# A change to a kernel

A Trainium2 kernel in raw Bass. Each change is traced through the code before it is run; then its result is given, and at the end why.

## The inputs

From the reference program:

~~~python
D_MODEL = 1024
BATCH = 1
SEQ = 256
DEPTH = 2
GRID_W = 64
CTX_LEN = 256
BLOCK = 128
WINDOW = 128
ROPE_THETA = 10000.0
A_HQ = 8
A_HKV = 2
A_HD = 64
B_H = 4
B_HD = 64
B_VD = 2 * B_HD
C_HQ = 8
C_HKV = 2
C_HD = 128
N_EXPERTS = 16
N_GROUPS = 4
EXPERTS_PER_GROUP = N_EXPERTS // N_GROUPS
TOP_K = 2
D_EXPERT = 512
N_EVEN = (DEPTH + 1) // 2
N_ODD = DEPTH // 2
ALPHA = (2 * DEPTH) ** 0.25
BETA = (8 * DEPTH) ** -0.25
LN_EPS = 1e-5
QK_EPS = 1e-6
SUBLN_EPS = 1e-5
EVEN_SPLITS = (A_HQ * A_HD, A_HKV * A_HD, A_HKV * A_HD, B_H * 2 * B_HD, B_H * 2 * B_HD, B_H * B_VD)
EVEN_IN = sum(EVEN_SPLITS)
EVEN_OUT = A_HQ * A_HD + B_H * B_VD
ODD_SPLITS = (C_HQ * C_HD, C_HKV * C_HD, C_HKV * C_HD)
ODD_IN = sum(ODD_SPLITS)
ODD_OUT = C_HQ * C_HD
DEPTH_2 = 4
N_MIXERS = 3
N_META = 16
NORM_EPS = 1e-6
FOX_HEADS = 16
FOX_HEAD_DIM = D_MODEL // FOX_HEADS
FOX_Q_BLOCK = 128
FOX_IN = 4 * D_MODEL + FOX_HEADS
GLA_HEADS = 4
GLA_DK = D_MODEL // 2 // GLA_HEADS
GLA_GATE_RANK = 16
def setup_inputs(seed=0):
    out = dict(first_inputs(seed))
    for name, value in second_inputs(seed + 1).items():
        if name != "x":
            out[name + "_2"] = value
    return out
def setup_inputs(seed=0):
    import zlib
    import numpy as np
    out = dict(_drawn_inputs(seed))
    spreads = {}
    factors = {'sink_logits': 8.0,
     'lam_k1': 8.0,
     'lam_q2': 5.041,
     'lam_k2': 6.836,
     'subln_g': 5.642,
     'q_norm_g': 8.0,
     'k_norm_g': 8.0,
     'fox_q_gain_2': 8.0,
     'fox_k_gain_2': 8.0,
     'gla_o_gain_2': 4.885,
     'gdn_o_gain_2': 7.314}
    for name, (base, spread) in spreads.items():
        noise = np.random.default_rng([zlib.crc32(name.encode()), seed]).standard_normal(out[name].shape)
        drawn = base * np.exp(spread * noise) if base else spread * noise
        out[name] = jnp.asarray(drawn.astype(out[name].dtype))
    for name, factor in factors.items():
        out[name] = (out[name] * factor).astype(out[name].dtype)
    return out
~~~

## The kernel

This version passes the check below. Parts that the changes do not touch are left out, as marked.

~~~python
from contextlib import ExitStack
import numpy as np
import concourse.bass as bass
from concourse import mybir
F32 = mybir.dt.float32
F32R = mybir.dt.float32r
U32 = mybir.dt.uint32
ACT = mybir.ActivationFunctionType
ALU = mybir.AluOpType
AX_X = mybir.AxisListType.X
P = 128
D = 1024
KC = D // P
# ... lines 14 to 20 left out
LN_EPS, QK_EPS, SUBLN_EPS, NORM_EPS = 1e-5, 1e-6, 1e-5, 1e-6
# ... lines 22 to 25 left out
T2 = META + SEQ
# ... lines 27 to 29 left out
TILES2 = [(0, META), (META, 128), (META + 128, 128)]
# ... lines 31 to 34 left out
WIDE = 256
# ... lines 36 to 46 left out
SMALL_AT = {}
_at = 0
for _name, _cols in SMALL_COLS:
    SMALL_AT[_name] = (_at, _cols)
# ... lines 51 to 55 left out
    rows = np.stack([token + 0 * np.arange(2), token + T1 * np.arange(2)], -1)
# ... lines 57 to 102 left out
    def __init__(self, sem, numbers):
        self.sem, self.numbers, self.n = sem, numbers, 0
    def mark(self, *name):
        self.n += 1
        self.numbers[name] = self.n
        return 1
    def at(self, *name):
        return self.numbers.get(name, 1)
# ... lines 111 to 116 left out
        self.X = self.sbuf("X", [P, KC, T1])
# ... lines 118 to 124 left out
        self.small = self.sbuf("small", [P, SMALL])
# ... lines 126 to 132 left out
            self.room = scope.enter_context(nc.sbuf_tensor("room", [P, self.room_size], F32))
# ... lines 134 to 154 left out
        self.rs_rows = self.stat[:].rearrange("p a t -> p (a t)")[:, 3 * T2:3 * T2 + 4]
        self.ps = ctx.enter_context(nc.psum_tensor("ps", [P, 8, 512], F32))
# ... lines 157 to 190 left out
    def s(self, name, rows=P):
        at, n = SMALL_AT[name]
        return self.small[0:rows, at:at + n]
    def carve(self, sizes, reserve=0):
        at, out = 0, {}
# ... lines 196 to 211 left out
    def in_place(self, view, T):
        at = view.offset - self.room[:].offset
        n = view.shape[2]
        return [self.room_part[:, at + k * n + T.start:at + k * n + T.stop] for k in range(KC)]
# ... lines 216 to 219 left out
        g0 = self.position
# ... lines 221 to 240 left out
def columns(w, c0):
    return w[:, c0:c0 + WIDE].rearrange("(k p) m -> p k m", p=P)
class StageCount:
    def __init__(self, count, stage):
        self.count, self.stage = count, stage
    def mark(self, *name):
        return self.count.mark(self.stage, *name)
    def at(self, *name):
        return self.count.at(self.stage, *name)
class Stage:
    def __init__(self, core):
        self.c = core
        core.uid += 1
        kind = type(self).__name__
        self.pe, self.act, self.dve = (StageCount(core.count(f"{kind}_{e}"), core.uid) for e in ("tensor", "scalar", "vector"))
        self.tensor_done, self.scalar_done, self.vector_done = (x.count.sem for x in (self.pe, self.act, self.dve))
# ... lines 257 to 260 left out
    def tensor(self, pe):
        pass
    def scalar(self, act):
        pass
    def vector(self, dve):
        pass
# ... lines 267 to 273 left out
    SIDE = 4
    BANKS = (4, 5, 7)
    TURNED = 6
    def __init__(self, core, first, n, at=None):
        self.c, self.first, self.n = core, first, n
        self.g0 = core.plan([1] * n)
        self.f0 = core.finished - n
        self.m0, self.b0 = first, core.mod_batches
        core.mod_batches += 1
        if at is None:
            at = core.room_size - 4 * WIDE
        self.rows = core.room[:, at:at + 4 * WIDE].rearrange("p (j m) -> p j m", j=4)
        self.pick = core.room[:, at - 2:at]
# ... lines 287 to 315 left out
    def tensor(self, pe, step, steps):
        for s in self.share(step, steps):
            self.product(pe, s)
            if s > 0:
                self.turn(pe, s - 1)
        if step == steps - 1:
            self.turn(pe, self.n - 1)
    def scalar(self, act, step, steps):
        c = self.c
        for s in self.share(step, steps):
            act.wait_ge(c.mm_done, self.f0 + s + 1)
            if s >= 4:
                act.wait_ge(c.mod_turned, self.m0 + s - 3)
            act.activation(self.rows[:, s % 4, :], self.out(s), ACT.Copy).then_inc(c.mod_moved, 1)
# ... lines 330 to 333 left out
        dve.tensor_reduce(self.pick, c.s("ident").rearrange("p (g s) -> p s g", g=self.SIDE)[:, 0:2, :], AX_X, ALU.add)\
# ... lines 335 to 339 left out
        ps = c.ps[:, self.TURNED, 0:4 * self.n].rearrange("p (c s) -> p c s", s=2)
        for st in range(2):
            ins = dve.tensor_tensor(c.MOD[:, lo:hi, st], ps[:, :, st], c.s("b_mod")[:, lo:hi], ALU.add)
        ins.then_inc(done.count.sem, done.mark("bias"))
        dve.wait_ge(done.count.sem, done.at("bias"))
        for scale in (8, 32, 56, 80):
# ... lines 346 to 348 left out
                   .then_inc(done.count.sem, done.mark("scale"))
class Modulation(Stage):
    def __init__(self, core):
        super().__init__(core)
        self.slots = ModSlots(core, 0, 8, at=2)
# ... lines 354 to 358 left out
    def scalar(self, act):
        c = self.c
        act.wait_ge(c.small_in, 16)
        act.activation(c.s("cond"), c.s("cond"), ACT.Silu).then_inc(self.scalar_done, self.act.mark("cond"))
        self.slots.scalar(act, 0, 1)
    def tensor(self, pe):
        pe.wait_ge(self.scalar_done, self.act.at("cond"))
        self.slots.tensor(pe, 0, 1)
# ... lines 367 to 372 left out
        for layer, w in enumerate((fox[:, 0], gla, gdn, fox[:, 1])):
# ... lines 374 to 380 left out
        self.src, self.sources, self.items = src, sources, items
        self.parts = parts
        self.t0 = min(it[4] for it in items)
# ... lines 384 to 387 left out
        self.g0 = core.plan([sum(1 for it in items if it[0] == s) for s in range(len(sources))])
# ... lines 389 to 392 left out
        _, kind, lo, n, t0, tn, _ = self.items[i]
        rows, cols = (n, tn) if kind == "feature" else (tn, n)
# ... lines 395 to 400 left out
        for i, (s, kind, lo, n, t0, tn, _) in enumerate(self.items):
# ... lines 402 to 454 left out
def move_to(dst, scale=1.0):
# ... lines 456 to 459 left out
def feature_items(dst, slots, t0, tn, scale=1.0, first=0):
# ... lines 461 to 468 left out
        for t, (t0, tn) in enumerate(tiles):
# ... lines 470 to 472 left out
    def __init__(self, core, chunks, hd, tmp, mods):
        super().__init__(core)
        self.chunks, self.hd, self.tmp, self.mods = chunks, hd, tmp, mods
    def tensor(self, pe):
        c = self.c
        for i, x in enumerate(self.chunks):
            if i >= 4:
                pe.wait_ge(self.vector_done, self.dve.at("sin", i - 4))
            pe.matmul(c.ps[:, i % 4, 0:SEQ], c.s(f"rot{self.hd}"), x, start=True, stop=True).then_inc(self.tensor_done, self.pe.mark(i))
            self.mods.tensor(pe, i, len(self.chunks))
    def scalar(self, act):
        for i in range(len(self.chunks)):
            self.mods.scalar(act, i, len(self.chunks))
# ... lines 486 to 496 left out
            dve.tensor_tensor(x, x, t, ALU.add).then_inc(self.vector_done, self.dve.mark("sum", i))
        self.mods.finish(dve, self.dve)
class HeadNorm(Stage):
    def __init__(self, core, items, eps, sq, rs, after=1.0, halves=None, mods=None):
        super().__init__(core)
        self.mods = mods
        self.after = after
        self.items, self.sq, self.rs = items, sq, rs
        at = min(range(len(EPS)), key=lambda j: abs(EPS[j] * after * after / eps - 1.0))
        self.eps = core.s("eps")[:, at:at + 1]
        self.width = max(len(it[0]) for it in items)
        self.halves = halves
# ... lines 509 to 542 left out
        for i, (chunks, tn, _, _, gains, factor) in enumerate(self.items):
# ... lines 544 to 559 left out
class Attention(Stage):
    def __init__(self, core, items, p, s, pT, cols):
        super().__init__(core)
        self.items, self.p, self.sb, self.pT, self.cols = items, p, s, pT, cols
# ... lines 564 to 569 left out
        ident = c.s("ident")
# ... lines 571 to 589 left out
                tr.then_inc(self.tensor_done, self.pe.mark("turned", i))
# ... lines 591 to 623 left out
                                ins = dve.tensor_scalar(dst[:, covered:lo], src[:, covered:lo], it["scale"],
                                                        0.0 if qbias is None else qbias, ALU.mult, ALU.add)
# ... lines 626 to 668 left out
    def scalar(self, act):
        c, N = self.c, len(self.items)
        for step in range(N + 3):
            if step < N:
                i, it = step, self.items[step]
                R, K = it["rows"], it["keys"]
# ... lines 675 to 678 left out
                        act.wait_ge(self.tensor_done, self.pe.at("turned", i - 2))
# ... lines 680 to 687 left out
                act.wait_ge(self.tensor_done, self.pe.at("turned", i))
# ... lines 689 to 700 left out
    def __init__(self, core, layer, which, streams, nxt, shift_to=None, mods=None):
        super().__init__(core)
        self.mods = mods
        self.layer, self.which, self.streams, self.nxt, self.shift_to = layer, which, streams, nxt, shift_to
        self.t0 = streams[0][1]
        self.tn = 256 * len(streams)
# ... lines 707 to 717 left out
        col = self.layer * 16 + self.which * 8
# ... lines 719 to 734 left out
        mm.then_inc(self.tensor_done, self.pe.mark("sum"))
# ... lines 736 to 754 left out
        dve.wait_ge(self.tensor_done, self.pe.at("sum"))
# ... lines 756 to 777 left out
    def __init__(self, core, layer, t0, tn, m):
        super().__init__(core)
        self.layer, self.t0, self.tn, self.nt, self.m = layer, t0, tn, tn // P, m
# ... lines 781 to 787 left out
        mm.then_inc(self.tensor_done, self.pe.mark("logits"))
# ... lines 789 to 812 left out
        tr.then_inc(self.tensor_done, self.pe.mark("turned"))
    def scalar(self, act):
        c = self.c
        act.wait_ge(self.tensor_done, self.pe.at("logits"))
# ... lines 817 to 826 left out
        act.wait_ge(self.tensor_done, self.pe.at("turned"))
        rows = self.m["rows"][0:16, 0:self.tn]
# ... lines 829 to 841 left out
        bias = c.s("b_router").unsqueeze(1).to_broadcast([P, nt, 16])
# ... lines 843 to 912 left out
class FeedForward(Stage):
    def __init__(self, core, t0, tn, groups, gate, up, down, gates=0):
        super().__init__(core)
        self.t0, self.tn, self.N = t0, tn, groups
        self.src = {"G": gate, "U": up, "D": down}
        self.gates = gates
        self.R = (groups - 2) // 2
        self.M0 = core.finished
        self.g0 = core.plan([2, 2] + [2, 2, 8] * (groups - 1) + [8])
        self.L0 = core.splits
        core.splits += 2 * 3 * groups
        self.s0, self.a0, self.q0 = core.silus, core.gates, core.muls
# ... lines 925 to 949 left out
    def at(v, i, per_round):
        return v if i is None else v + i * per_round
# ... lines 952 to 977 left out
    def tensor(self, pe):
        c, tn = self.c, self.tn
        Hh, Hl = c.HS
        Ah, Al = c.AS
        X = slice(0, tn)
# ... lines 983 to 986 left out
        def wide(kind, n, i=None):
            wh, wl = split_slot(kind, n, i, KC)
            for u in range(2):
# ... lines 990 to 995 left out
                M = slice(u * P, (u + 1) * P)
# ... lines 997 to 1003 left out
        def down(n, i=None):
            wh, wl = split_slot("D", n, i, 2)
            pe.wait_ge(c.gated_done, self.at(self.a0 + 2 * n + 2, i, 4))
            for j in range(KC):
                pe.wait_ge(c.add_done, self.at(self.d0 + 8 * n + j - 3, i, 16))
                out = c.ps[:, 4 + j % 4, 0:tn]
                M = slice(j * P, (j + 1) * P)
# ... lines 1011 to 1029 left out
        c, tn = self.c, self.tn
# ... lines 1031 to 1080 left out
        c, tn = self.c, self.tn
# ... lines 1082 to 1113 left out
        def add(n, js, i=None):
# ... lines 1115 to 1148 left out
class Experts(FeedForward):
# ... lines 1150 to 1153 left out
        self.layer = gates - 1
# ... lines 1155 to 1194 left out
    def tensor(self, pe):
        self.either(pe, "pe", super().tensor, self.gathered_tensor)
    def scalar(self, act):
        self.either(act, "act", super().scalar, self.gathered_scalar)
    def vector(self, dve):
        self.either(dve, "dve", super().vector, self.gathered_vector)
# ... lines 1201 to 1226 left out
        at = self.at
        C = CAPACITY
# ... lines 1229 to 1247 left out
        def rows(e, half, i=None):
# ... lines 1249 to 1311 left out
        c, N, nt, at = self.c, self.N, self.nt, self.at
        C = CAPACITY
# ... lines 1314 to 1386 left out
    def gathered_vector(self, dve):
        c, N, nt, at = self.c, self.N, self.nt, self.at
        C = CAPACITY
# ... lines 1390 to 1442 left out
        for t in range(nt):
            dve.wait_ge(self.outputs_in[t], 32)
            first, second = (c.token_out[:, j, t, :] for j in range(2))
            dve.tensor_tensor(first, first, second, ALU.add).then_inc(self.picks_added, 1)
class Move:
    def __init__(self, engine, fn, then=None):
        self.engine, self.fn, self.then = engine, fn, then
class Normed(Stage):
    ROOT_BANK = 4
    def normed(self, gain, T, parts, sq, ready):
        self.gain, self.T, self.tn, self.parts, self.sq, self.ready = gain, T, T.stop - T.start, parts, sq, ready
# ... lines 1454 to 1483 left out
class Stream:
# ... lines 1485 to 1497 left out
    def upper(self, act, s):
# ... lines 1499 to 1501 left out
        for half in range(2):
            W = slice(half * SLOT // 2, (half + 1) * SLOT // 2)
            act.activation(self.slot_parts(s)[0][:, W], c.ring[:, g % SLOTS, W], ACT.Copy).then_inc(c.hi_done, 1)
# ... lines 1505 to 1516 left out
    def moved(self, i):
        engine = self.items[i][6].engine
        return (self.vector_done, self.dve.at("moved", i)) if engine == "vector" else (self.scalar_done, self.act.at("moved", i))
    def product(self, pe, i, first_chunk):
        c = self.c
        s, kind, lo, n, t0, tn, _ = self.items[i]
        if i >= 4:
            pe.wait_ge(*self.moved(i - 4))
# ... lines 1525 to 1535 left out
    def move_scalar(self, act, i):
        move = self.items[i][6]
        if move.engine == "scalar":
            act.wait_ge(self.c.mm_done, self.f0 + i + 1)
            move.fn(act, self.out(i)).then_inc(self.scalar_done, self.act.mark("moved", i))
        elif move.then:
            act.wait_ge(self.vector_done, self.dve.at("moved", i))
# ... lines 1543 to 1546 left out
    def move_vector(self, dve, i):
        move = self.items[i][6]
        if move.engine == "vector":
            dve.wait_ge(self.c.mm_done, self.f0 + i + 1)
            move.fn(dve, self.out(i)).then_inc(self.vector_done, self.dve.mark("moved", i))
# ... lines 1552 to 1554 left out
class NormProject(Stream, Normed):
    def __init__(self, core, gain, sources, items, sq, behind=None, zero=()):
        Stage.__init__(self, core)
        self.stream(core, sources, items)
        self.normed(gain, slice(0, T2), core.x_parts, sq, behind and behind.added)
        self.behind, self.zero = behind, zero
        self.flows = behind is not None
        if behind:
            behind.next = self
        self.zeroed = core.count("zeroed")
    def lower_ahead(self, dve, half):
        self.lower(dve, 0, (half,))
    def tensor(self, pe):
        c = self.c
        for i in range(len(self.items)):
            self.product(pe, i, 0)
            if i == 0:
                self.root_tensor(pe)
            if i == 3:
                pe.wait_ge(self.vector_done, self.dve.at("root"))
# ... lines 1575 to 1580 stand in the diff
    def scalar(self, act):
        c = self.c
# ... lines 1583 to 1597 stand in the diff
        self.split_vector(dve)
        self.lower(dve, 1)
        self.lower(dve, 2)
# ... lines 1601 to 1606 stand in the diff
            for n, x in enumerate(self.zero):
# ... lines 1608 to 1613 stand in the diff
        T = slice(first, T2)
        items = [(s, "feature", m * P, P, first, T2 - first,
                  Move("vector", self.adder(2 * s + m, T))) for s in range(4) for m in range(2)]
        self.stream(core, sources, items)
        self.src, self.factor, self.T, self.first = [src[:, k, T] for k in range(KC)], factor, T, first
        self.parts = [[core.h_flat[:, k * T2:k * T2 + T2 - first] for k in range(KC)], core.in_place(src, T)]
        self.next = None
    def adder(self, k, T):
        return lambda dve, ps: dve.tensor_tensor(self.c.X[:, k, T], self.c.X[:, k, T], ps, ALU.add)
    def added(self, eng, k):
        eng.wait_ge(*self.moved(k))
    def tensor(self, pe):
        for i in range(len(self.items)):
            self.product(pe, i, self.first)
# ... lines 1628 to 1630 left out
    def scalar(self, act):
        for k in range(KC):
            if self.factor is not None:
                act.wait_ge(self.vector_done, self.dve.at("times", k))
            act.activation(self.parts[0][k], self.src[k], ACT.Copy).then_inc(self.scalar_done, self.act.mark("hi", k))
        for i in range(len(self.items)):
            self.move_scalar(act, i)
# ... lines 1638 to 1655 left out
class SwiGlu(Normed):
    def __init__(self, core, gain, first, gate, up, down, behind):
        super().__init__(core)
        groups = D_FF // WIDE
        T = slice(first, T2)
        acc = core.ACC[:].rearrange("p k t -> p (k t)")
        room = core.room_part
# ... lines 1663 to 1703 left out
    def at(v, i, per_round):
        return v if i is None else v + i * per_round
# ... lines 1706 to 1731 left out
    def tensor(self, pe):
# ... lines 1733 to 1737 left out
        def wide(kind, n, i=None):
            p = self.pos(kind, n)
            wh, wl = split_slot(p, i, KC)
            for u in range(2):
# ... lines 1742 to 1747 left out
                M = slice(u * P, (u + 1) * P)
# ... lines 1749 to 1760 left out
        def down(n, i=None):
# ... lines 1762 to 1765 left out
            for j in range(KC):
                pe.wait_ge(c.add_done, self.at(self.d0 + 8 * n + j - 3, i, 16))
                out = c.ps[:, 4 + j % 4, 0:tn]
                M = slice(j * P, (j + 1) * P)
# ... lines 1770 to 1897 left out
class EvenProject(Stream, Stage):
    flows = True
    def __init__(self, core, behind, sources, items):
        super().__init__(core)
        self.behind = behind
        self.stream(core, sources, [it[:6] + (Move("scalar", it[6]),) for it in items])
        self.parts = [chunks_of(core.ACC_part), chunks_of(core.H_part)]
    def tensor(self, pe):
        for i in range(len(self.items)):
            self.product(pe, i, 0)
# ... lines 1908 to 1910 left out
    def scalar(self, act):
# ... lines 1912 to 1914 left out
        for k in range(KC):
            for st, t0 in ((0, 0), (1, CTX)):
                ins = act.activation(self.parts[0][k][:, t0:t0 + 256], c.X[:, k, t0:t0 + 256], ACT.Identity,
                                     bias=c.mod(0, 0, k, st), scale=c.mod(0, 1, k, st))
# ... lines 1919 to 1922 left out
    def vector(self, dve):
# ... lines 1924 to 1927 left out
        def modulated(k):
            for st, t0 in ((0, 0), (1, CTX)):
                ins = dve.tensor_scalar(c.H[:, k, t0:t0 + 256], c.X[:, k, t0:t0 + 256], c.mod(0, 1, k, st), c.mod(0, 0, k, st),
                                        ALU.mult, ALU.add)
            ins.then_inc(self.vector_done, self.dve.mark("h", k))
# ... lines 1933 to 1944 left out
class EvenHeads(Stage):
    def __init__(self, core, QK, KZ, KZB, lam, tmp, mods):
# ... lines 1947 to 1953 left out
        for x in (KZ, KZB):
            pairs = x.rearrange("p (a o) t -> p a o t", o=2)
            self.zero += [pairs[64:P, :, 0, :], pairs[0:64, :, 1, :]]
        self.zeroed = core.count("zeroed")
    def tensor(self, pe):
        c = self.c
        for i, j in enumerate(self.order):
            if i >= 4:
                pe.wait_ge(self.vector_done, self.dve.at("sin", i - 4))
            pe.matmul(c.ps[:, i % 4, 0:SEQ], c.s("rot64"), self.QK[:, j, CTX:T1], start=True, stop=True)\
              .then_inc(self.tensor_done, self.pe.mark(i))
            self.mods.tensor(pe, i, len(self.order))
    def scalar(self, act):
        act.wait_ge(self.vector_done, self.dve.at("lam", 1))
        act.activation(self.lam[:, 0:2], self.lam[:, 0:2], ACT.Exp).then_inc(self.scalar_done, self.act.mark("exp"))
        for i, j in enumerate(self.order):
            self.mods.scalar(act, i, len(self.order))
            if j in self.copies:
                act.wait_ge(self.vector_done, self.dve.at("sum", i))
                for dst, src in self.copies[j]:
                    act.activation(dst, src, ACT.Copy)
        act.wait_ge(self.zeroed.sem, self.zeroed.at("even", len(self.zero) - 1))
    def vector(self, dve):
# ... lines 1977 to 1982 left out
        for j in range(2):
            dve.wait_ge(self.vector_done, self.dve.at("lam product", j))
            dve.reduce_sum(self.lam[:, j:j + 1], c.stat[:, j, 0:64], AX_X).then_inc(self.vector_done, self.dve.mark("lam", j))
        for i, j in enumerate(self.order):
# ... lines 1987 to 1989 left out
            if i >= 2:
                dve.wait_ge(self.vector_done, self.dve.at("sum", i - 2))
            dve.tensor_tensor(t, c.ps[:, i % 4, 0:SEQ], c.s("sin64"), ALU.mult).then_inc(self.vector_done, self.dve.mark("sin", i))
            dve.tensor_tensor(x, x, c.s("cos64"), ALU.mult).then_inc(self.vector_done, self.dve.mark("cos", i))
            dve.wait_ge(self.vector_done, self.dve.at("cos", i))
            dve.tensor_tensor(x, x, t, ALU.add).then_inc(self.vector_done, self.dve.mark("sum", i))
        dve.wait_ge(self.scalar_done, self.act.at("exp"))
        dve.tensor_tensor(self.lam[:, 2:3], self.lam[:, 1:2], self.lam[:, 0:1], ALU.subtract)\
           .then_inc(self.vector_done, self.dve.mark("lam difference"))
        dve.wait_ge(self.vector_done, self.dve.at("lam difference"))
        dve.tensor_scalar(self.lam[:, 3:4], self.lam[:, 2:3], -LAM_INIT, None, ALU.add)
        self.mods.finish(dve, self.dve)
    def pool(self, pool):
        pool.wait_ge(self.c.stage_done, 3 * self.number)
        for n, x in enumerate(self.zero):
# ... lines 2005 to 2054 stand in the diff
        super().__init__(core)
        self.behind = behind
    def sync(self, sp):
        c = self.c
        for k in range(KC):
            self.behind.added(sp, k)
            sp.dma_start(c.dram["outT"][k * P:(k + 1) * P, :], c.X[:, k, META:T2]).then_inc(c.stored, 16)
        sp.wait_ge(c.stored, 16 * KC)
class GlaGates(Stage):
    def __init__(self, core, m):
        super().__init__(core)
        self.m = m
    def tensor(self, pe):
# ... lines 2068 to 2077 left out
    def scalar(self, act):
        c, m = self.c, self.m
        for h in range(4):
            act.wait_ge(self.tensor_done, self.pe.at("z", h))
            act.activation(m["b"][:, h, :], c.ps[:, 1 + h, 0:T2], ACT.Identity,
                                      bias=c.s("gla_ba")[:, h:h + 1]).then_inc(self.scalar_done, self.act.mark("z", h))
        act.wait_ge(self.vector_done, self.dve.at("abs"))
        act.activation(m["e"], m["e"], ACT.Exp, scale=-1.0).then_inc(self.scalar_done, self.act.mark("e"))
        act.wait_ge(self.scalar_done, self.act.at("e"))
        act.activation(m["e"], m["e"], ACT.Ln, bias=1.0).then_inc(self.scalar_done, self.act.mark("ln"))
    def vector(self, dve):
# ... lines 2089 to 2092 left out
        dve.scalar_tensor_tensor(m["e"], m["b"], -1.0, m["b"], ALU.mult, ALU.max).then_inc(self.vector_done, self.dve.mark("abs"))
        dve.memset(m["one"], 1.0).then_inc(self.vector_done, self.dve.mark("one"))
        dve.wait_ge(self.scalar_done, self.act.at("ln"))
        dve.scalar_tensor_tensor(m["g"], m["b"], 0.0, m["e"], ALU.min, ALU.subtract).then_inc(self.vector_done, self.dve.mark("g"))
# ... lines 2097 to 2101 left out
class GlaScores(Stage):
    def __init__(self, core, m):
        super().__init__(core)
        self.m = m
# ... lines 2106 to 2129 left out
    def scalar(self, act):
        c, m = self.c, self.m
        for l in range(LEVELS):
            d = self.view(m["e"], l)
            act.wait_ge(self.vector_done, self.dve.at("diff", l))
            act.activation(m["e"], m["e"], ACT.Exp, scale=-1.0 / 16.0).then_inc(self.scalar_done, self.act.mark("decay", l))
    def vector(self, dve):
# ... lines 2137 to 2139 left out
        def keep(l):
# ... lines 2141 to 2143 left out
            for t in (1, 2):
                ins = dve.copy_predicated(m["A"][:, t - 1, :, :], mask.unsqueeze(1).to_broadcast([P, 4, P]),
                                          c.ps[:, 3 * (l % 2) + t - 1, :].rearrange("p (h t) -> p h t", h=4))
            if l <= 3:
                ins = dve.copy_predicated(m["A0"][0:META, :, :],
# ... lines 2149 to 2153 left out
        for l in range(LEVELS):
# ... lines 2155 to 2158 left out
            if l <= 3:
                n = b.shape[1]
                ins = dve.tensor_tensor(e, b, b[:, :, half - 1:half].to_broadcast([P, n, 2 * half]), ALU.subtract)
            else:
                n = b.shape[2]
                for h in range(4):
                    ins = dve.tensor_tensor(e[:, h], b[:, h],
# ... lines 2166 to 2175 left out
class GlaOutput(Stage):
    def __init__(self, core, m):
        super().__init__(core)
        self.m = m
    def vector(self, dve):
# ... lines 2181 to 2189 left out
        for t in range(2):
            for h in range(4):
                dve.wait_ge(self.tensor_done, self.pe.at("kv", t, h))
                S = m["S"][:, h, :]
                if t == 0:
                    ins = dve.tensor_copy(S, c.ps[:, 4 + h % 2, 0:256])
                else:
                    dve.wait_ge(self.scalar_done, self.act.at("eb"))
                    dve.wait_ge(self.tensor_done, self.pe.at("o", t, 2 * h + 1))
                    ins = dve.scalar_tensor_tensor(S, S, m["ebl"][:, h:h + 1], c.ps[:, 4 + h % 2, 0:256],
# ... lines 2200 to 2216 left out
    def tensor(self, pe):
        c, m = self.c, self.m
        for t, (t0, tn) in enumerate(TILES2):
# ... lines 2220 to 2228 left out
            for u in range(8):
# ... lines 2230 to 2233 left out
                A = m["A0"][0:tn, h, :] if t == 0 else m["A"][0:tn, t - 1, h, :]
# ... lines 2235 to 2252 left out
    def __init__(self, core, pre, tmp):
        super().__init__(core)
        self.pre, self.tmp = pre, tmp
# ... lines 2256 to 2271 left out
    def scalar(self, act):
        c = self.c
        for i in range(24):
            act.wait_ge(self.vector_done, self.dve.at("tap", i, 3))
            act.activation(self.pre[:, i, 3:3 + T2], self.tmp[:, i % 4, :], ACT.Silu).then_inc(self.scalar_done, self.act.mark(i))
class GdnGates(Stage):
    def __init__(self, core, m):
        super().__init__(core)
        self.m = m
# ... lines 2281 to 2346 left out
class GdnChunk(Stage):
    def __init__(self, core, m, t):
        super().__init__(core)
        self.m, self.t = m, t
        self.t0, self.tn = TILES2[t]
        self.levels = (self.tn - 1).bit_length()
# ... lines 2353 to 2399 left out
    def vector(self, dve):
        c, m, t0, n = self.c, self.m, self.t0, self.tn
        T = slice(t0, t0 + n)
# ... lines 2403 to 2424 left out
        for l in range(self.levels):
# ... lines 2426 to 2428 left out
            X, XT = m["Xm"][0:n, :, 0:n], m["XT"][0:n, :, 0:n]
# ... lines 2430 to 2442 left out
    def scalar(self, act):
# ... lines 2444 to 2451 left out
        for h in range(8):
            act.activation(m["KD"][0:n, h, :], self.head(4, h, P), ACT.Copy, scale=m["bl"][0:n, h:h + 1])
            ins = act.activation(m["VB"][0:n, h, :], self.head(6, h, P), ACT.Copy, scale=m["beta"][0:n, self.t, h:h + 1])
# ... lines 2455 to 2467 left out
def first_stack(c):
# ... lines 2469 to 2473 left out
    QK, KZ, V, OT = m["QK"], m["KZ"], m["V"], m["OT"]
# ... lines 2475 to 2486 left out
    for h in range(8):
        r, g = 64 * (h % 2), h // 4
        R = slice(r, r + 64)
# ... lines 2490 to 2514 left out
    Q, K, V, OT = m["Q"], m["K"], m["V"], m["OT"]
# ... lines 2516 to 2565 left out
def normed_features(c, dst, slots, t0, tn, scale=None, then=None):
    out = []
    for j, s in enumerate(slots):
        for m in range(2):
            x = dst[:, 2 * j + m, t0:t0 + tn]
            out.append((s, "feature", m * P, P, t0, tn, by_root(c, x, t0, scale, then and then(x))))
    return out
def normed_tokens(c, dst, slots):
    out = []
    for j, s in enumerate(slots):
        for t, (t0, tn) in enumerate(TILES2):
            move = (lambda x, t, tn: lambda act, ps: act.activation(x, ps, ACT.Copy, scale=c.rs_rows[0:tn, t:t + 1]))(
                dst[0:tn, t, j * WIDE:(j + 1) * WIDE], t, tn)
            out.append((s, "token", 0, WIDE, t0, tn, Move("scalar", move)))
    return out
def in_place(func):
    return lambda x: lambda act: act.activation(x, x, func)
# ... lines 2583 to 2606 stand in the diff
        R = slice(r, r + 64)
        pair = slice((h // 2) * P, (h // 2 + 1) * P)
        for t, (t0, tn) in enumerate(TILES2):
            if t0 < first:
                continue
            keys = t0 + tn
            minus_c = (c.s("ident")[:, h:h + 1].to_broadcast([P, P]), m["CT"][:, 0:keys])
            items.append(dict(
                rows=P, keys=keys, scale=1.0, maps=[[(Q[:, h // 2, t0:t0 + P], KZ[h][:, 0:keys]), minus_c]],
                qbias=m["C"][:, t, h:h + 1], masks=[(c.s("causal")[:, 0:tn], t0, keys)],
                values=[(TILES2[b][0], P, V[:, b, pair]) for b in range(t + 1)],
                out_rows=(r, 64), out=OT[R, h // 2, t0:t0 + tn]))
    yield Attention(c, items, m["p"], m["s"], m["pT"], m["col"])
    yield AddProject(c, OT, m["G"], [columns(d["fox_w_out"][j], s * WIDE) for s in range(4)], first)
def gla(c, layer, behind):
# ... lines 2622 to 2629 left out
    sq = [m["e"].rearrange("p h t -> p (h t)")[:, k * T2:(k + 1) * T2] for k in range(4)]
# ... lines 2631 to 2638 left out
    OT = m["OT"]
# ... lines 2640 to 2643 left out
def gdn(c, layer, behind):
# ... lines 2645 to 2655 left out
    sq = [m["OT"][:, k, :] for k in range(KC)]
# ... lines 2657 to 2669 left out
    OT = m["OT"]
# ... lines 2671 to 2673 left out
def second_stack(c):
    behind = None
    for i, mixer in enumerate((lambda b: fox(c, 0, 0, b), lambda b: gla(c, 1, b), lambda b: gdn(c, 2, b),
# ... lines 2677 to 2679 left out
        behind = swiglu(c, i, stage, META if i == 3 else 0)
# ... lines 2681 to 2722 left out
def lay_out(inputs):
# ... lines 2724 to 2739 left out
    small = {
# ... lines 2741 to 2747 left out
        "fox_bf": rows(x["fox_b_f_2"]), "fox_qg": np.tile(x["fox_q_gain_2"].T, (2, 1)),
        "fox_kg": np.tile(x["fox_k_gain_2"].T, (2, 1)),
# ... lines 2750 to 2778 left out
~~~

## The check

Each version is built for the chip and then run in the instruction-level simulator with its race detector on. The run must end, and the outputs must be finite and agree with the reference within bounds. A version can fail by a data race, a semaphore race, a deadlock, NaN or inf, wrong values, a read of memory that it has not written, or a refusal by the build. The simulator fills memory that was never written with NaN and refuses most reads of bytes that still belong to an earlier tile. The race detector takes semaphore waits and drains, with what follows from them, as order. Queue order serves between TensorE's matmuls and transposes, except in the row-tile case below; on another engine it does not order a compute instruction's write after an earlier compute instruction's read, whatever the distance. It also counts as data races, when nothing orders them, two engines on one PSUM bank and 32-partition quadrant, reads included; two matmuls from different row tiles of one tiling mode into one bank and quadrant; and two Pool instructions in which different Q7 cores both read or both write the same 16 partitions, the cores being counted from each operand's start partition. A wait on an engine's compute instruction covers its earlier compute instructions. Most reads of SBUF or PSUM bytes last written under another tensor's name are refused, padding included.

## Change 1, to the kernel above

~~~diff
--- before.py
+++ after.py
@@ -1575,6 +1575,7 @@
                 for t, (t0, tn) in enumerate(TILES2):
                     mm = pe.matmul(c.ps[0:tn, 5, t:t + 1], self.rs[:, t0:t0 + tn], c.s("ident")[:, 0:1], start=True, stop=True)
                 mm.then_inc(self.tensor_done, self.pe.mark("rows"))
+            self.beside_tensor(pe, i)
     def scalar_early(self, act):
         self.upper(act, 0)
         self.upper(act, 1)
@@ -1583,15 +1584,17 @@
         self.split_scalar(act)
         self.root_scalar(act)
         self.upper(act, 2)
-        act.wait_ge(self.tensor_done, self.pe.at("rows"))
-        for t, (t0, tn) in enumerate(TILES2):
-            ins = act.activation(c.rs_rows[0:tn, t:t + 1], c.ps[0:tn, 5, t:t + 1], ACT.Copy)
-        ins.then_inc(self.scalar_done, self.act.mark("rows"))
-        act.wait_ge(self.scalar_done, self.act.at("rows"))
-        if self.zero:
-            act.wait_ge(self.zeroed.sem, self.zeroed.at(self.g0, len(self.zero) - 1))
         for i in range(len(self.items)):
             self.move_scalar(act, i)
+            if i == 3:
+                act.wait_ge(self.tensor_done, self.pe.at("rows"))
+                for t, (t0, tn) in enumerate(TILES2):
+                    ins = act.activation(c.rs_rows[0:tn, t:t + 1], c.ps[0:tn, 5, t:t + 1], ACT.Copy)
+                ins.then_inc(self.scalar_done, self.act.mark("rows"))
+                act.wait_ge(self.scalar_done, self.act.at("rows"))
+                if self.zero:
+                    act.wait_ge(self.zeroed.sem, self.zeroed.at(self.g0, len(self.zero) - 1))
+            self.beside_scalar(act, i)
     def vector(self, dve):
         if not self.behind:
             self.lower(dve, 0)
@@ -1601,6 +1604,13 @@
         self.root_vector(dve)
         for i in range(len(self.items)):
             self.move_vector(dve, i)
+            self.beside_vector(dve, i)
+    def beside_tensor(self, pe, i):
+        pass
+    def beside_scalar(self, act, i):
+        pass
+    def beside_vector(self, dve, i):
+        pass
     def pool(self, pool):
         if self.zero:
             pool.wait_ge(self.vector_done, self.dve.at("lo", KC - 1))
@@ -1608,6 +1618,120 @@
                 if n:
                     pool.wait_ge(self.zeroed.sem, self.zeroed.at(self.g0, n - 1))
                 pool.memset(x, 0.0).then_inc(self.zeroed.sem, self.zeroed.mark(self.g0, n))
+class FoxProject(NormProject):
+    SUM_BANK = 5
+    SIDE = 4
+    def __init__(self, core, gain, sources, items, sq, behind, zero, m, heads, wf, bf):
+        super().__init__(core, gain, sources, items, sq, behind, zero)
+        self.m, self.heads, self.wf, self.bf = m, heads, wf, bf
+        self.squares, self.roots = sq[0:4], sq[4:8]
+        self.turns = {4 + 2 * n: n for n in range(6)} | {10 + n: n for n in range(6, 16)}
+    def turned(self, t, tn):
+        return self.c.ps[0:tn, self.SUM_BANK, 16 + 16 * t:32 + 16 * t]
+    def beside_tensor(self, pe, i):
+        c, m = self.c, self.m
+        n = self.turns.get(i + 2)
+        if n is not None:
+            pe.wait_ge(self.scalar_done, self.act.at("head square", n))
+            if n >= 2:
+                pe.wait_ge(self.scalar_done, self.act.at("head root", n - 2))
+            pe.matmul(c.ps[:, 6 + n % 2, 0:self.heads[n][0].shape[1]], c.s("ones64"), self.squares[n % 4][:, 0:self.heads[n][0].shape[1]],
+                      start=True, stop=True).then_inc(self.tensor_done, self.pe.mark("head sum", n))
+        if i == 17:
+            for k in range(KC):
+                g = k % self.SIDE
+                mm = pe.matmul(c.ps[32 * g:32 * g + 32, self.ROOT_BANK, 0:T2], self.wf[:, 16 * k:16 * k + 32], c.X[:, k, 0:T2],
+                               start=(k < self.SIDE), stop=(k >= KC - self.SIDE))
+            mm.then_inc(self.tensor_done, self.pe.mark("logits"))
+        if i == 19:
+            pe.wait_ge(self.scalar_done, self.act.at("logits"))
+            pe.wait_ge(self.vector_done, self.dve.at("pick"))
+            for t, (t0, tn) in enumerate(TILES2):
+                mm = pe.matmul(self.turned(t, tn), m["OT"][:, 0, t0:t0 + tn], m["pick"], start=True, stop=True)
+            mm.then_inc(self.tensor_done, self.pe.mark("turned"))
+        if i == 24:
+            pe.wait_ge(self.vector_done, self.dve.at("log", 2))
+            for q, (q0, qn) in enumerate(TILES2):
+                for s in range(q + 1):
+                    sn = TILES2[s][1]
+                    upto = c.s("upto" if s == q else "ones")[0:sn, 0:qn]
+                    pe.matmul(c.ps[0:qn, self.ROOT_BANK, q * 16:(q + 1) * 16], upto, m["lf"][0:sn, s, :], start=(s == 0), stop=(s == q))
+                for s in range(q + 1):
+                    sn = TILES2[s][1]
+                    upto = c.s("upto" if s == q else "ones")[0:sn, 0:qn]
+                    mm = pe.matmul(c.ps[0:16, self.SUM_BANK, 64 + q0:64 + q0 + qn], m["lf"][0:sn, s, :], upto,
+                                   start=(s == 0), stop=(s == q))
+            mm.then_inc(self.tensor_done, self.pe.mark("sums"))
+    def beside_scalar(self, act, i):
+        c, m = self.c, self.m
+        n = self.turns.get(i + 3)
+        if n is not None:
+            x = self.heads[n][0]
+            act.wait_ge(*self.moved(n))
+            if n >= 4:
+                act.wait_ge(self.tensor_done, self.pe.at("head sum", n - 4))
+            act.activation(self.squares[n % 4][:, 0:x.shape[1]], x, ACT.Square).then_inc(self.scalar_done, self.act.mark("head square", n))
+        n = self.turns.get(i + 1)
+        if n is not None:
+            tn = self.heads[n][0].shape[1]
+            act.wait_ge(self.tensor_done, self.pe.at("head sum", n))
+            if n >= 4:
+                act.wait_ge(self.vector_done, self.dve.at("head", n - 4))
+            scale = self.heads[n][3]
+            act.activation(self.roots[n % 4][:, 0:tn], c.ps[:, 6 + n % 2, 0:tn], ACT.Sqrt, bias=self.heads[n][4],
+                           scale=1.0 / (64 * scale ** 2)).then_inc(self.scalar_done, self.act.mark("head root", n))
+        if i == 18:
+            act.wait_ge(self.tensor_done, self.pe.at("logits"))
+            act.activation(m["OT"][:, 0, :], c.ps[:, self.ROOT_BANK, 0:T2], ACT.Copy).then_inc(self.scalar_done, self.act.mark("logits"))
+        if i == 21:
+            for t, (t0, tn) in enumerate(TILES2):
+                w = m["w"][0:tn, t, :]
+                act.wait_ge(self.vector_done, self.dve.at("abs", t))
+                act.activation(w, w, ACT.Exp, scale=-1.0).then_inc(self.scalar_done, self.act.mark("exp", t))
+            for t, (t0, tn) in enumerate(TILES2):
+                w = m["w"][0:tn, t, :]
+                act.wait_ge(self.scalar_done, self.act.at("exp", t))
+                act.activation(w, w, ACT.Ln, bias=1.0).then_inc(self.scalar_done, self.act.mark("log", t))
+        if i == 26:
+            act.wait_ge(self.tensor_done, self.pe.at("sums"))
+            for q, (q0, qn) in enumerate(TILES2):
+                act.activation(m["C"][0:qn, q, :], c.ps[0:qn, self.ROOT_BANK, q * 16:(q + 1) * 16], ACT.Copy)
+            act.activation(m["CT"][0:16, :], c.ps[0:16, self.SUM_BANK, 64:64 + T2], ACT.Copy, scale=-1.0)
+    def beside_vector(self, dve, i):
+        c, m = self.c, self.m
+        if i == 2:
+            dve.tensor_reduce(m["pick"], c.s("ident").rearrange("p (g h) -> p h g", g=self.SIDE)[:, 0:16, :], AX_X, ALU.add)\
+               .then_inc(self.vector_done, self.dve.mark("pick"))
+        n = self.turns.get(i)
+        if n is not None:
+            x, gain, halves = self.heads[n][0:3]
+            tn = x.shape[1]
+            root = self.roots[n % 4][:, 0:tn]
+            dve.wait_ge(self.scalar_done, self.act.at("head root", n))
+            dve.reciprocal(root, root).then_inc(self.vector_done, self.dve.mark("head root", n))
+            dve.wait_ge(self.vector_done, self.dve.at("head root", n))
+            if halves:
+                for r in (0, 64):
+                    R = slice(r, r + 64)
+                    ins = dve.scalar_tensor_tensor(halves[r // 64][R, 0:tn], x[R], gain[R], root[R], ALU.mult, ALU.mult)
+            else:
+                ins = dve.scalar_tensor_tensor(x, x, gain, root, ALU.mult, ALU.mult)
+            ins.then_inc(self.vector_done, self.dve.mark("head", n))
+        if i == 20:
+            dve.wait_ge(self.tensor_done, self.pe.at("turned"))
+            for t, (t0, tn) in enumerate(TILES2):
+                dve.scalar_tensor_tensor(m["z"][0:tn, t, :], self.turned(t, tn), c.rs_rows[0:tn, t:t + 1], self.bf[0:tn],
+                                         ALU.mult, ALU.add).then_inc(self.vector_done, self.dve.mark("logits", t))
+            for t, (t0, tn) in enumerate(TILES2):
+                z = m["z"][0:tn, t, :]
+                dve.wait_ge(self.vector_done, self.dve.at("logits", t))
+                dve.scalar_tensor_tensor(m["w"][0:tn, t, :], z, -1.0, z, ALU.mult, ALU.max)\
+                   .then_inc(self.vector_done, self.dve.mark("abs", t))
+        if i == 22:
+            for t, (t0, tn) in enumerate(TILES2):
+                dve.wait_ge(self.scalar_done, self.act.at("log", t))
+                dve.scalar_tensor_tensor(m["lf"][0:tn, t, :], m["z"][0:tn, t, :], 0.0, m["w"][0:tn, t, :], ALU.min, ALU.subtract)\
+                   .then_inc(self.vector_done, self.dve.mark("log", t))
 class AddProject(Stream, Stage):
     def __init__(self, core, src, factor, sources, first):
         super().__init__(core)
@@ -2005,50 +2129,6 @@
             if n:
                 pool.wait_ge(self.zeroed.sem, self.zeroed.at("even", n - 1))
             pool.memset(x, 0.0).then_inc(self.zeroed.sem, self.zeroed.mark("even", n))
-class LogForget(Stage):
-    def __init__(self, core, wf, bf, m):
-        super().__init__(core)
-        self.wf, self.bf, self.m = wf, bf, m
-    def tensor(self, pe):
-        c, m = self.c, self.m
-        for t, (t0, tn) in enumerate(TILES2):
-            for k in range(KC):
-                mm = pe.matmul(c.ps[0:tn, 0, t * 16:(t + 1) * 16], c.X[:, k, t0:t0 + tn], self.wf[:, k, :],
-                               start=(k == 0), stop=(k == KC - 1))
-            mm.then_inc(self.tensor_done, self.pe.mark("f", t))
-        pe.wait_ge(self.vector_done, self.dve.at("lf", 2))
-        for q, (q0, qn) in enumerate(TILES2):
-            for s in range(q + 1):
-                sn = TILES2[s][1]
-                upto = c.s("upto" if s == q else "ones")[0:sn, 0:qn]
-                pe.matmul(c.ps[0:qn, 1, q * 16:(q + 1) * 16], upto, m["lf"][0:sn, s, :], start=(s == 0), stop=(s == q))
-            for s in range(q + 1):
-                sn = TILES2[s][1]
-                upto = c.s("upto" if s == q else "ones")[0:sn, 0:qn]
-                mm = pe.matmul(c.ps[0:16, 2, q0:q0 + qn], m["lf"][0:sn, s, :], upto, start=(s == 0), stop=(s == q))
-            mm.then_inc(self.tensor_done, self.pe.mark("c", q))
-    def vector(self, dve):
-        c, m = self.c, self.m
-        for t, (t0, tn) in enumerate(TILES2):
-            z, w = m["z"][0:tn, t, :], m["w"][0:tn, t, :]
-            dve.wait_ge(self.tensor_done, self.pe.at("f", 2))
-            dve.scalar_tensor_tensor(z, c.ps[0:tn, 0, t * 16:(t + 1) * 16], c.rs_rows[0:tn, t:t + 1], self.bf[0:tn], ALU.mult, ALU.add).then_inc(self.vector_done, self.dve.mark("z", t))
-            dve.wait_ge(self.vector_done, self.dve.at("z", t))
-            dve.scalar_tensor_tensor(w, z, -1.0, z, ALU.mult, ALU.max).then_inc(self.vector_done, self.dve.mark("abs", t))
-            dve.wait_ge(self.scalar_done, self.act.at("ln", t))
-            dve.scalar_tensor_tensor(m["lf"][0:tn, t, :], z, 0.0, w, ALU.min, ALU.subtract).then_inc(self.vector_done, self.dve.mark("lf", t))
-    def scalar(self, act):
-        c, m = self.c, self.m
-        for t, (t0, tn) in enumerate(TILES2):
-            w = m["w"][0:tn, t, :]
-            act.wait_ge(self.vector_done, self.dve.at("abs", t))
-            act.activation(w, w, ACT.Exp, scale=-1.0).then_inc(self.scalar_done, self.act.mark("e", t))
-            act.wait_ge(self.scalar_done, self.act.at("e", t))
-            act.activation(w, w, ACT.Ln, bias=1.0).then_inc(self.scalar_done, self.act.mark("ln", t))
-        act.wait_ge(self.tensor_done, self.pe.at("c", 2))
-        for q, (q0, qn) in enumerate(TILES2):
-            act.activation(m["C"][0:qn, q, :], c.ps[0:qn, 1, q * 16:(q + 1) * 16], ACT.Copy)
-            act.activation(m["CT"][0:16, q0:q0 + qn], c.ps[0:16, 2, q0:q0 + qn], ACT.Copy, scale=-1.0)
 class Store(Stage):
     flows = True
     def __init__(self, core, behind):
@@ -2583,24 +2663,24 @@
 def fox(c, j, layer, behind, first=0):
     d = c.dram
     m = c.carve({"Q": (8, T2), "K": (8, T2), "V": (3, 1024), "G": (8, T2), "OT": (8, T2), "z": (3, 16), "w": (3, 16),
-                 "lf": (3, 16), "C": (3, 16), "CT": (T2,), "KZ15": (T2,), "pT": (2, 512), "col": (4, 8)})
+                 "lf": (3, 16), "C": (3, 16), "CT": (T2,), "KZ15": (T2,), "pick": (16,), "pT": (2, 512), "col": (4, 8)})
     m["p"], m["s"] = c.H[:, 0:4, :], c.H[:, 4:8, :]
     Q, K, V, OT = m["Q"], m["K"], m["V"], m["OT"]
     acc = c.ACC[:].rearrange("p k t -> p (k t)")
     KZ = [acc[:, h * T2:(h + 1) * T2] for h in range(15)] + [m["KZ15"]]
     w = d["fox_w_in"][j]
     pairs = acc[:, 0:14 * T2].rearrange("p (a t) -> p a t", a=7)
-    sq = [c.room[:, 12512 + k * T2:12512 + (k + 1) * T2] for k in range(KC)]
-    yield NormProject(c, c.s("norm_mix")[:, layer * KC:(layer + 1) * KC], [columns(w, s * WIDE) for s in range(16)],
-                      normed_features(c, Q, range(4), first, T2 - first) + normed_features(c, K, range(4, 8), 0, T2)
-                      + normed_tokens(c, V, range(8, 12))
-                      + normed_features(c, m["G"], range(12, 16), first, T2 - first, then=in_place(ACT.Sigmoid)),
-                      sq, behind, [V[:, 0, :], m["CT"], m["C"], pairs[64:P, :, 0:T2], pairs[0:64, :, T2:2 * T2], KZ[14][64:P], KZ[15][0:64]])
-    yield LogForget(c, c.s("fox_wf").rearrange("p (j k e) -> p j k e", j=2, k=KC)[:, j], c.s("fox_bf")[:, j * 16:(j + 1) * 16], m)
-    yield HeadNorm(c, [([Q[:, n, first:T2]], T2 - first, c.s("ones64"), 64, [c.s("fox_qg")[:, j:j + 1]], None) for n in range(8)],
-                   NORM_EPS, m["s"], m["p"], after=64 ** -0.5)
-    yield HeadNorm(c, [([K[:, n, :]], T2, c.s("ones64"), 64, [c.s("fox_kg")[:, j:j + 1]], None) for n in range(8)],
-                   NORM_EPS, m["s"], m["p"], halves=[KZ[2 * n:2 * n + 2] for n in range(8)])
+    sq = [c.room[:, 12528 + k * T2:12528 + (k + 1) * T2] for k in range(KC)]
+    heads = [(K[:, n, :], c.s("fox_kg")[:, j:j + 1], KZ[2 * n:2 * n + 2], 1.0, c.s("eps")[:, 3:4]) for n in range(8)]
+    heads += [(Q[:, n, first:T2], c.s("fox_qg")[:, j:j + 1], None, 64 ** -0.5, c.s("eps")[:, 4:5]) for n in range(8)]
+    at = 16 * KC * j
+    yield FoxProject(c, c.s("norm_mix")[:, layer * KC:(layer + 1) * KC],
+                     [columns(w, s * WIDE) for s in (4, 5, 6, 7, 0, 1, 2, 3, 8, 9, 10, 11, 12, 13, 14, 15)],
+                     normed_features(c, K, range(0, 4), 0, T2) + normed_features(c, Q, range(4, 8), first, T2 - first)
+                     + normed_tokens(c, V, range(8, 12))
+                     + normed_features(c, m["G"], range(12, 16), first, T2 - first, then=in_place(ACT.Sigmoid)),
+                     sq, behind, [V[:, 0, :], m["CT"], m["C"], pairs[64:P, :, 0:T2], pairs[0:64, :, T2:2 * T2], KZ[14][64:P], KZ[15][0:64]],
+                     m, heads, c.small[:, SMALL_AT["fox_wf"][0] + at:], c.s("fox_bf")[:, j * 16:(j + 1) * 16])
     items = []
     for h in range(16):
         r = 64 * (h % 2)
~~~

### Trace

1. The hunks, in order.
- `NormProject.tensor`, `.scalar` and `.vector` gain `beside_*` hooks. The ACT read of `rows` and the wait for `zeroed` move from before the loop to `i == 3`.
- `FoxProject` is new. It uses PSUM banks 4 to 7, `sq` as `squares`/`roots`, and `OT`, `pick`, `z`, `w`, `lf`, `C`, `CT`.
- `LogForget` is removed.
- `fox` adds `pick` to the carve and shifts `sq` by 16. It reorders the weight columns to K, Q, V, G and drops two `HeadNorm` stages.

2. Items. K gives items 0..7, Q 8..15, V 16..27 (4 slots × 3 tiles) and G 28..35. Sources 0..3 are now columns 4..7 and feed K; sources 4..7 are columns 0..3 and feed Q. Head n is therefore item n, as `self.moved(n)` assumes. `turns` is {4:0, 6:1, 8:2, 10:3, 12:4, 14:5, 16:6, ..., 25:15}, so every head has a turn.

3. Does the moved `rows` read come too late? Its first printed ACT consumers are the `normed_tokens` moves from i=16, after the wait on `at("rows")` at i=3. DVE reads `rs_rows` at i=20, after `at("turned")`. PE issued that only after ACT's `logits` (i=18), which is later than `rows`. The zeroed V block is written from i=16 and `C`/`CT` at i=26, all after the `zeroed` wait.

4. Deadlock, first trips. PE i=2 waits for square 0, issued by ACT at i=1, which waits for `moved(0)`. That needs the root and product 0, and PE issues `root_tensor` at i=0. PE i=3 issues `rows`, which ACT takes at i=3. ACT then waits for head sum 0 from PE i=2. DVE i=4 waits for head root 0 from ACT i=3.
Middle: head 6 has turn 16, so its square is at ACT 13 (needing `moved(6)`), its sum at PE 14, its root at ACT 15 and its product at DVE 16.
Last: head 15 goes ACT 22, PE 23, ACT 24, DVE 25. PE waits on earlier ACT steps, and ACT on PE or DVE steps no later than its own. The hidden ring refills inside the moves precede the hooks, so the printed waits form no cycle.

5. Gate chain: PE 17, ACT 18, PE 19, DVE 20, ACT 21, DVE 22, PE 24, ACT 26. Each wait names the previous link, so this chain ends.

6. Square and root buffers. `squares[n % 4]` is rewritten after `at("head sum", n - 4)`, and PE waited on the square before that sum. `roots[n % 4]` is rewritten after DVE's `("head", n - 4)`. For n<4 the old contents are the norm's own squares. The wait on `moved(0)` follows the root, hence the matmuls that consumed them; this takes the feature moves of hidden `by_root` to depend on the root.
DVE reads the root after `head root`, waits on its own reciprocal, then multiplies. The `x` it reads was moved before the square that this root follows.

7. Banks 6 and 7. Sum n overwrites bank 6+n%2 only after `head root n-2`, the ACT read of that bank. The first sum follows `moved(0)`, and thus the DVE additions of the stage behind. Bank pressure resolves without a collision.

8. Bank 4. `root_tensor` used it, and PE waited for `root` at i=3. The logits at i=17 write partitions 32g..32g+31, starting at k=0..3 and accumulating at k=4..7. The Trainium skill's PSUM page gives a zero region as a bank times the quadrants written, so g=1's start leaves g=0's sum alone. All K are 128, so there are four column tiles and no distinct row tiles. 272 fp32 columns are 1088 bytes, inside 2 KiB. ACT reads after `logits`; the write at i=24 follows it through `turned` and `log`.

9. Bank 5. `rows` uses columns 0..2, `turned` 16..63 and `sums` 64..335, which fits 512. Each `start` clears bits but no data, and each accumulating group finishes before the next start in that bank. PE at 19 is behind ACT's row read, PE at 24 behind DVE's read through `at("log", 2)`. ACT at 26 waits for `sums`, the last PE write there.

10. Is the folded logit right? `wf[:, 16*k:16*k+32]` has 16 true columns and 16 belonging to the next chunk. `pick[p,h]` is the sum over g of `ident[p, 32g+h]` for h<16, so partitions 32g+16..32g+31 have weight zero. The four group partials add to the sum over eight chunks. The neighbours must be finite: for j=1, k=7 the columns run to 144, past this layer's 128. The open-ended slice from `c.small` permits that if 16 more columns exist. `SMALL_COLS` is left out, but `fox_bf` is a further small table, and the others in `lay_out` are finite data.

11. `OT[:, 0, :]` is written by ACT in full before PE reads it, and `pick` by DVE at i=2 before `at("pick")`. `z`, `w` and `lf` are written then read with waits on `logits`, `abs`, `exp` and `log`. ACT is in SBUF or PSUM throughout; DVE's gate instruction has one PSUM input. The split products use start partitions 0 or 64 for both inputs and the output, hence one quadrant. The VectorE page's hazard of two SBUF inputs in different quadrants does not arise.

12. KZ. The even half writes partitions 0..63 and the odd 64..127; the zero views are the complements. Pool and DVE touch disjoint partitions. ACC was already zeroed during this stage after `lo`, and DVE's KZ writes come after DVE's own `lo` and a chain through ACT's root.

13. Normalisation. The root is sqrt(sum/(64·scale²)+bias). For K the bias needed is 1e-6, for Q 64e-6, matching what the old `HeadNorm` selection sought with `after`. Whether `eps` columns 3 and 4 hold these is in left-out lines. The Attention `scale=1.0` still fits, as Q carries 1/8.

14. Removed waits. `LogForget` and both `HeadNorm` stages supplied stage boundaries, but their results (`C`, `CT`, KZ, Q) now all precede the end of `FoxProject`, and `Attention` sets no `flows`. The removed and new kinds each account for three named counters.

15. Space. The carve up to `KZ15` ends at 12512, `pick` at 12528, where `sq` starts; it ends at 14704, 16 columns further than before. `sq` covers `pT` and `col`, used only in Attention. `room_size` and the layout of the stage behind are left out, so the total cannot be formed.

16. Forecast: no printed line leaves a race or a cycle. The riskiest new access is the column-tiled logit in bank 4 with its overhanging stationary slice. It is closed by `start=(k < self.SIDE)` per quadrant and the zeros of `pick`. What remains open is the hidden table order, the `eps` indices and the room end. A pass is expected.

Verdict before the run: it passes the check (chance of passing: 78 in 100).

### Result

The version passed the check.

## Why change 1 passed

A near version deadlocked:

~~~text
DeadlockException: Deadlock detected!
simulate(): machine quiescent with 63 timeline(s) still parked — deadlock:
  core 0 I-21325: parked on SemWait { wait: SyncWait { sync_type: semaphore, id: 196, ant_name: Some("FoxProject_tensor"), wait_mode: sem_ge_imm, wait_value: Some(3), wait_reg: None }, receive_overhead_ns: 8 }
  core 0 I-27465: parked on SemWait { wait: SyncWait { sync_type: semaphore, id: 114, ant_name: Some("hi_done"), wait_mode: sem_ge_imm, wait_value: Some(437), wait_reg: None }, receive_overhead_ns: 7 }
[cut]
~~~

From that version to this one:

~~~diff
--- before.py
+++ after.py
@@ -1585,13 +1585,14 @@
         self.root_scalar(act)
         self.upper(act, 2)
-        act.wait_ge(self.tensor_done, self.pe.at("rows"))
-        for t, (t0, tn) in enumerate(TILES2):
-            ins = act.activation(c.rs_rows[0:tn, t:t + 1], c.ps[0:tn, 5, t:t + 1], ACT.Copy)
-        ins.then_inc(self.scalar_done, self.act.mark("rows"))
-        act.wait_ge(self.scalar_done, self.act.at("rows"))
-        if self.zero:
-            act.wait_ge(self.zeroed.sem, self.zeroed.at(self.g0, len(self.zero) - 1))
         for i in range(len(self.items)):
             self.move_scalar(act, i)
+            if i == 3:
+                act.wait_ge(self.tensor_done, self.pe.at("rows"))
+                for t, (t0, tn) in enumerate(TILES2):
+                    ins = act.activation(c.rs_rows[0:tn, t:t + 1], c.ps[0:tn, 5, t:t + 1], ACT.Copy)
+                ins.then_inc(self.scalar_done, self.act.mark("rows"))
+                act.wait_ge(self.scalar_done, self.act.at("rows"))
+                if self.zero:
+                    act.wait_ge(self.zeroed.sem, self.zeroed.at(self.g0, len(self.zero) - 1))
             self.beside_scalar(act, i)
     def vector(self, dve):
~~~

The riskiest place was the handshake around head 0. PE at i=2 does `pe.wait_ge(self.scalar_done, self.act.at("head square", n))`. ACT issues that square in `beside_scalar` at i=1 (`turns.get(4)` is 0). PE issues the `rows` matmuls only at i=3, after it. ACT's wait on `rows` must therefore come after its step 1.

The line that keeps it right is `if i == 3:` around ACT's `rows` block. ACT has then been through `move_scalar` for items 0 to 3 and has issued square 0, so PE passes i=2 and reaches `rows`. ACT's wait for head sum 0, in the same step, is met by PE's i=2.

The near version kept the `rows` wait before the loop. ACT waited for PE i=3, PE i=2 waited for ACT i=1: a cycle. Its message shows an instruction parked on `FoxProject_tensor` at 3. Likely this is ACT on `rows`, the third mark if `root_tensor` adds one, then head sum 0, then `rows`; the marks in `root_tensor` are left out. The wait on `hi_done` at 437 is likely a consequence.

In plain `NormProject` the early wait was harmless, because PE waited on no later ACT step before `rows`. The rule is in the code: each queue issues in order, so a wait may not stand ahead of work its signaller needs. The same order on a chip: not run.

The trace in hindsight. Step 4 decided it: it ran PE i=2, ACT i=1, PE i=3 and ACT i=3 in order, the very cycle the near version closes. Step 3 showed that the moved read still precedes its consumers. Recounted: 12512, 12528 and 14704 for the room, 1088 bytes in bank 4, columns 16 to 63 and 64 to 335 in bank 5. Step 4 on ring refills and step 6 on `by_root` rested on left-out lines. So did step 10 on the columns past the second layer's weights, step 13 on the `eps` columns and step 15 on `room_size`. The pass settles those for the simulator only, and not the `eps` columns, where a small wrong value could pass within the bounds.

To carry over. When a hook inside one engine's loop adds a wait on another engine, check every wait that the other engine makes before its loop: its signal must not come from a later step of the engine that now waits.
